# A change to a kernel

A Trainium2 kernel in raw Bass. Each change is traced through the code before it is run; then its result is given, and at the end why.

## The inputs

From the reference program:

~~~python
D_MODEL = 1024
BATCH = 1
SEQ = 2048
DEPTH = 1
DEC_BATCH = 8
DEC_SEQ = 8
PAST_LEN = 4096
PAGE_SIZE = 128
HD = 64
N_ATT_HEADS = D_MODEL // 128
ATT_WIDTH = N_ATT_HEADS * HD
MLSTM_HEADS = 4
MLSTM_WIDTH = D_MODEL - ATT_WIDTH
MLSTM_HD = MLSTM_WIDTH // MLSTM_HEADS
ROT_DIM = HD // 4
ROPE_THETA = 500000.0
DILATED = ((128, 1), (512, 4), (2048, 16))
MAX_WINDOW = 2048
BLOCK = 128
CONV_W = 4
CHUNK = 128
D_FF = 4 * D_MODEL
EPS = 1e-6
IN_SIZES = (ATT_WIDTH, ATT_WIDTH, ATT_WIDTH, 2 * MLSTM_WIDTH, MLSTM_WIDTH, MLSTM_WIDTH, 2 * MLSTM_HEADS)
IN_COLS = sum(IN_SIZES)
IN_SPLITS = tuple(int(s) for s in np.cumsum(IN_SIZES)[:-1])
kernel_name = 'dilated_swa_mlstm_hybrid_step'
_drawn_inputs = setup_inputs
def setup_inputs(seed: int = 0) -> dict:
    key = jax.random.key(seed)
    ks = jax.random.split(key, 20)
    nrm = jax.random.normal
    wb = min(MAX_WINDOW, PAST_LEN)
    f_bias = jnp.linspace(3.0, 6.0, MLSTM_HEADS, dtype=jnp.float32)[None, :] + 0.1 * nrm(ks[9], (DEPTH, MLSTM_HEADS))
    i_bias = 0.1 * nrm(ks[10], (DEPTH, MLSTM_HEADS))
    return {
        'x_prompt': nrm(ks[0], (BATCH, SEQ, D_MODEL), jnp.float32),
        'x_sample': nrm(ks[1], (DEC_BATCH, DEC_SEQ, D_MODEL), jnp.float32),
        'cache_win_k': nrm(ks[2], (DEPTH, DEC_BATCH, wb, N_ATT_HEADS, HD), jnp.float32),
        'cache_win_v': nrm(ks[3], (DEPTH, DEC_BATCH, wb, N_ATT_HEADS, HD), jnp.float32),
        'state_conv': nrm(ks[4], (DEPTH, DEC_BATCH, CONV_W - 1, 2 * MLSTM_WIDTH), jnp.float32),
        'state_C': 0.2 * nrm(ks[5], (DEPTH, DEC_BATCH, MLSTM_HEADS, MLSTM_HD, MLSTM_HD), jnp.float32),
        'state_n': 0.2 * nrm(ks[6], (DEPTH, DEC_BATCH, MLSTM_HEADS, MLSTM_HD), jnp.float32),
        'state_m': jax.random.uniform(ks[7], (DEPTH, DEC_BATCH, MLSTM_HEADS), jnp.float32, 0.0, 4.0),
        'norm1_g': 1.0 + 0.01 * nrm(ks[8], (DEPTH, D_MODEL)),
        'w_in': nrm(ks[11], (DEPTH, D_MODEL, IN_COLS)) * D_MODEL ** -0.5,
        'b_gate': jnp.concatenate([i_bias, f_bias], axis=-1),
        'w_conv': nrm(ks[12], (DEPTH, CONV_W, 2 * MLSTM_WIDTH)) * CONV_W ** -0.5,
        'b_conv': 0.01 * nrm(ks[13], (DEPTH, 2 * MLSTM_WIDTH)),
        'mh_norm_g': 1.0 + 0.01 * nrm(ks[14], (DEPTH, MLSTM_WIDTH)),
        'w_out': nrm(ks[15], (DEPTH, D_MODEL, D_MODEL)) * D_MODEL ** -0.5,
        'norm2_g': 1.0 + 0.01 * nrm(ks[16], (DEPTH, D_MODEL)),
        'w_up': nrm(ks[17], (DEPTH, D_MODEL, D_FF)) * D_MODEL ** -0.5,
        'w_down': nrm(ks[18], (DEPTH, D_FF, D_MODEL)) * D_FF ** -0.5,
        'norm_f_g': 1.0 + 0.01 * nrm(ks[19], (D_MODEL,)),
    }
def setup_inputs(seed=0):
    import zlib
    import numpy as np
    out = dict(_drawn_inputs(seed))
    spreads = {}
    factors = {'norm1_g': 2.942,
     'mh_norm_g': 45.689,
     'norm2_g': 32.355,
     'norm_f_g': 32.677,
     'b_conv': 8.0}
    for name, (base, spread) in spreads.items():
        noise = np.random.default_rng([zlib.crc32(name.encode()), seed]).standard_normal(out[name].shape)
        drawn = base * np.exp(spread * noise) if base else spread * noise
        out[name] = __import__('jax').numpy.asarray(drawn.astype(out[name].dtype))
    for name, factor in factors.items():
        out[name] = (out[name] * factor).astype(out[name].dtype)
    return out
~~~

## The kernel

This version passes the check below. Parts that the changes do not touch are left out, as marked.

~~~python
import itertools
import numpy as np
import concourse.bass as bass
from concourse import mybir
from contextlib import ExitStack
F32 = mybir.dt.float32
F32R = mybir.dt.float32r
BF16 = mybir.dt.bfloat16
ALU = mybir.AluOpType
ACT = mybir.ActivationFunctionType
AX = mybir.AxisListType
P = 128
D = 1024
KC = D // P
SEQ = 2048
DEC_B, DEC_T = 8, 8
NS = DEC_B * DEC_T
# ... lines 18 to 20 left out
H, HD = 8, 64
AW = H * HD
ROT = HD // 4
MH, MD = 4, 128
# ... lines 25 to 28 left out
NEG = -1.0e30
NCH = SEQ // P
QK, KK, VK, OB, VB = range(5)
CONVW = 4
FRONT = 3 * KC * 512 + 2 * D + 2 * (4 + 8 * P) + 2 * (8 * P + NS)
SHARED_AT = FRONT
REC_AT = SHARED_AT + 2184
# ... lines 36 to 43 stand in the diff
        self.eng, self.sem, self.n, self.moved = eng, sem, 0, 0
    def mark(self, ins):
# ... lines 46 to 69 left out
class Norm:
# ... lines 71 to 75 left out
        self.hi, self.lo, self.tr, self.ident = hi, lo, tr, ident
        self.x_in = [sem(f"{tag}_x_in{s}") for s in range(2)]
        self.ssq, self.var, self.root, self.xn_ready, self.turned, self.hi_ready, self.lo_ready = (
            sem(f"{tag}_{n}") for n in ("ssq", "var", "root", "xn", "turned", "hi", "lo"))
    def load(self, sp, T, s, first):
        if not first:
            sp.wait_ge(self.xn_ready, T - 1)
        sp.dma_start(self.xb[:, s], self.rows_of(T)).then_inc(self.x_in[s], 16)
# ... lines 84 to 86 left out
    def act_square(self, act, T, s, half, first):
# ... lines 88 to 91 left out
        self.nc.scalar.activation(self.xn[:, s], self.xb[:, s], ACT.Square,
                                  accum_out=q[:, s, 0:1]).then_inc(self.ssq, 1)
# ... lines 94 to 151 left out
    def head_square(self, act, T):
# ... lines 153 to 155 left out
        self.nc.scalar.activation(self.junk[:, T % 2], self.head_x(T), ACT.Square,
                                  accum_out=self.stats[:, 0, T:T + 1]).then_inc(self.ssq, 1)
# ... lines 158 to 225 left out
    def pe_group(self, pe, n, after=None):
# ... lines 227 to 238 left out
        ins = nc.tensor.matmul(out, al, bh, start=False, stop=(k == n - 1))
# ... lines 240 to 249 left out
        ins = nc.tensor.matmul(out, a, bl, start=False, stop=(k == n - 1))
# ... lines 251 to 253 left out
def project(K):
    nc, sem = K.nc, K.sem
# ... lines 256 to 260 left out
    with ExitStack() as ctx:
        def sb(name, shape, dt=F32):
            return ctx.enter_context(nc.sbuf_tensor("p1_" + name, shape, dt))
# ... lines 264 to 266 left out
        def front(name, at, shape, dt=F32):
# ... lines 268 to 298 left out
        bank = [ctx.enter_context(nc.psum_tensor(f"p1_bank{i}", [P, 512], F32)) for i in range(8)]
        ident = K.ident
        wq_in, wt_in, hi_half, lo_half = sem("p1_wq_in"), sem("p1_wt_in"), sem("p1_hi_half"), sem("p1_lo_half")
        gain_in, state_in, wg_in = sem("p1_gain_in"), sem("p1_state_in"), sem("p1_wg_in")
# ... lines 303 to 501 left out
        def _(act):
# ... lines 503 to 552 left out
            def keep(g, b, t, slot):
# ... lines 554 to 560 left out
                dst = K.win[b] if b in (KK, VK) and T < SEQ // P else K.proj[b]
# ... lines 562 to 884 left out
        self.K, self.bank = K, bank
# ... lines 886 to 909 left out
        K, s, t = self.K, self.s, self.t
        RP, R = self.RP, self.R
        for kind, name in ((0, "ig"), (1, "fg")):
# ... lines 913 to 916 left out
        K, nc, s, t = self.K, self.K.nc, self.s, self.t
# ... lines 918 to 925 left out
        K, nc, s = self.K, self.K.nc, self.s
# ... lines 927 to 934 left out
        K, nc, s, t = self.K, self.K.nc, self.s, self.t
# ... lines 936 to 945 left out
        K, nc, s, t = self.K, self.K.nc, self.s, self.t
# ... lines 947 to 961 left out
        A, s, t = self.K.nc.scalar.activation, self.s, self.t
# ... lines 963 to 969 left out
        A, s, t, own = self.K.nc.scalar.activation, self.s, self.t, self.own
# ... lines 971 to 975 left out
        own.mark(A(self.WTI, self.MP, ACT.Exp, bias=self.NGT))
# ... lines 977 to 1004 left out
        K, s, RP = self.K, self.s, self.RP
# ... lines 1006 to 1013 left out
class Slots:
    BANKS = 4
    FIRST = 3
    def __init__(self):
# ... lines 1018 to 1023 left out
        self.count = len(self.sets)
        span = self.count - self.FIRST
        self.at = {}
# ... lines 1027 to 1029 left out
        order = []
# ... lines 1031 to 1037 left out
        self.place = {group: k for k, group in enumerate(order)}
        self.taken, counts = {}, {"a": 0, "d": 0}
# ... lines 1040 to 1043 left out
        self.order = order
# ... lines 1045 to 1047 left out
        kind, m = piece.rstrip("0123456789"), int(piece.lstrip("Sxinc"))
# ... lines 1049 to 1073 left out
def mix_prompt(K):
    nc, sem = K.nc, K.sem
# ... lines 1076 to 1078 left out
    T = Slots()
    with ExitStack() as ctx:
        def sb(name, shape, dt=F32):
            return ctx.enter_context(nc.sbuf_tensor("mx_" + name, shape, dt))
# ... lines 1083 to 1123 left out
        v_ready = [sem(f"mx_v_ready{a}") for a in range(3)]
# ... lines 1125 to 1161 left out
        def _(sp):
# ... lines 1163 to 1171 left out
            def load_gb(m):
                p = m % 2
                sp.dma_start(gb[:, p], K.ng_rows[MH * m:MH * (m + 1), :].partition_broadcast(P)).then_inc(gb_in[p], 16)
# ... lines 1175 to 1182 left out
            sp.dma_start(mhg[:], K.ins["mh_norm_g"].partition_broadcast(P)).then_inc(s["gain_in"], 16)
            for a in range(3):
                for n in range(LEAD[a]):
                    sp.wait_ge(v_ready[a], n + 1)
                    load_v(a, n + 1)
            for g in range(T.count + 6):
                for m in T.pieces(g - 1, "c"):
                    if m + 2 < NCH:
# ... lines 1191 to 1194 left out
                if g == T.count:
                    for a in range(3):
                        sp.wait_ge(v_ready[a], NCH)
# ... lines 1198 to 1203 stand in the diff
                    sp.dma_start(queries(K.parts[a], a, n), part[a][:, n % 2].rearrange("p h c -> p (h c)")).then_inc(part_out[a][n % 2], 16)
                    if n + LEAD[a] + 1 < NCH:
                        sp.wait_ge(v_ready[a], n + LEAD[a] + 1)
                        load_v(a, n + LEAD[a] + 1)
                if g == 20:
                    sp.wait_ge(s["staged_turned"], 2 * NCH)
                    load_keys(sp, K.k_first, K.ins["cache_kt"], 0, s["next_in"])
                    load_sample_rows(K, sp, s["next_in"])
                for m in T.pieces(g - 5, "in"):
                    sp.wait_ge(s["hb"], m + 1)
                    sp.dma_start(K.mix[m * P:(m + 1) * P, AW:D], hb[:, m % 2].rearrange("p h d -> p (h d)")).then_inc(hb_out[m % 2], 16)
# ... lines 1215 to 1217 left out
        def _(pool):
# ... lines 1219 to 1226 left out
            def values_in(a, n):
# ... lines 1228 to 1230 left out
                g_.tensor_copy(vh[a][:, n % 2, :, 0:HD], v_raw[a][:].rearrange("p (h d) -> p h d", h=H)).then_inc(v_ready[a], 1)
# ... lines 1232 to 1239 left out
            def queries_in(a, n):
                if n >= 2:
                    pool.wait_ge(s["scores"], T.last_set(n - 2, a) + 1)
# ... lines 1243 to 1248 left out
            pool.wait_ge(s["q_out"], NCH)
# ... lines 1250 to 1252 left out
            pool.wait_ge(s["gain_in"], 16)
            for g in range(T.count + 6):
                for m in T.pieces(g - 1, "in"):
# ... lines 1256 to 1262 left out
                    pool.wait_ge(s["gs"], m + 1)
                    if m:
# ... lines 1265 to 1270 stand in the diff
                        values_in(a, n + LEAD[a])
                if g < T.count and T.sets[g][1] and T.sets[g][2] == 0 and T.sets[g][0] + 1 < NCH:
                    queries_in(T.sets[g][1], T.sets[g][0] + 1)
                for m in T.pieces(g - 2, "S"):
                    if m + 1 < NCH:
# ... lines 1276 to 1283 left out
        def _(act):
# ... lines 1285 to 1290 left out
            def exps(g):
# ... lines 1292 to 1294 left out
                for half in range(2):
# ... lines 1296 to 1298 left out
                    ins.then_inc(s["exps"], 1)
            def weights(m):
# ... lines 1301 to 1303 left out
                for h in range(MH):
                    ins = A(wm[:, h], arg[:, h], ACT.Exp, bias=K.tab_p[:, 0, MH * m + h:MH * m + h + 1])
                ins.then_inc(s["wm"], 1)
            act.wait_ge(s["k_out"], NCH)
            exps(0)
            for g in range(T.count + 5):
                for m in T.pieces(g, "x"):
                    act.wait_ge(s["hh"], m)
                    for e in range(2):
# ... lines 1313 to 1316 left out
                                    scale=K.tab_p[:, 1, MH * m + h:MH * m + h + 1])
# ... lines 1318 to 1331 stand in the diff
                        act.wait_ge(s["made"], T.made(T.values(g - 2)[-1]))
# ... lines 1333 to 1338 left out
                for m in T.pieces(g - 2, "in"):
                    act.wait_ge(s["ms"], m + 1)
# ... lines 1341 to 1346 stand in the diff
            v = nc.vector
# ... lines 1348 to 1355 left out
            for n in range(NCH):
# ... lines 1357 to 1360 left out
            def maxes(g):
# ... lines 1362 to 1364 left out
                dve.wait_ge(s["scores"], g + 1)
# ... lines 1366 to 1368 left out
                table = mk[:, 2 * a + 2 - blocks if a < 2 else 4:2 * a + 2 if a < 2 else 5].rearrange("p b k -> p (b k)")
# ... lines 1370 to 1390 left out
                    taken_out(v.tensor_tensor(scT[:], rot[T.bank(("S", m, 0))][:].rearrange("p (h t) -> p h t", h=MH), wm[:], ALU.mult))
# ... lines 1392 to 1447 left out
        def _(pe):
            mm, tp = nc.tensor.matmul, nc.tensor.transpose
# ... lines 1450 to 1464 left out
            def scores(g):
# ... lines 1466 to 1537 left out
class OutHead:
    EARLY = 2
    def __init__(self, K):
        place, sem = K.place, K.sem
        self.K = K
        self.w_hi = place("out_w_hi", 0, [P, KC, D], F32R)
        at = REC_AT + -REC_AT % P
# ... lines 1545 to 1547 left out
        ma0, mb0 = place("out_ma0", at + 9776, [P, AW]), place("out_mb0", at + 10288, [P, AW])
        self.st = place("out_st", at + 10800, [P, 2, 8, 3, H])
        mb1 = place("out_mb1", SHARED_AT + 1584, [P, AW])
        at = 8192
        ma1 = place("out_ma1", LAST_AT + KT * P, [P, AW])
# ... lines 1553 to 1557 left out
        self.small = place("out_small", at + 10240, [P, 8])
        self.w_in = [sem(f"out_w_in{q}") for q in range(4)]
# ... lines 1560 to 1565 stand in the diff
            sem("out_" + n) for n in ("turned", "hi", "lo", "prod_mm", "added"))
    def load_w(self, sp, q):
        sp.dma_start(self.w_raw[:, 2 * q:2 * q + 2], self.K.ins["w_out"][:, 2 * q:2 * q + 2, :]).then_inc(self.w_in[q], 16)
    def load(self, sp, t):
        K, p, rows = self.K, t % 2, slice(t * P, (t + 1) * P)
        sp.dma_start(self.pt[p][:], K.parts[:, rows, :].rearrange("a p (h c) -> p a h c", h=H)).then_inc(self.tile_in[p], 16)
        sp.dma_start(self.mb[p][:], K.mix[rows, AW:D]).then_inc(self.tile_in[p], 16)
# ... lines 1573 to 1598 left out
    def exp(self, act, t):
        act.wait_ge(self.shifted, t + 1)
        S = self.st[:, t % 2]
        self.K.nc.scalar.activation(S[:, 1], S[:, 1], ACT.Exp).then_inc(self.exps, 1)
    def shift(self, dve, chain, t):
        v, p = self.K.nc.vector, t % 2
        neg, S = self.pt[p][:, :, :, HD + 1], self.st[:, p]
# ... lines 1606 to 1611 left out
        q, S = self.pt[p], self.st[:, p]
# ... lines 1613 to 1623 left out
        q, S = self.pt[p], self.st[:, p]
# ... lines 1625 to 1634 left out
        place, sem, nh = K.place, K.sem, self.NH
# ... lines 1636 to 1650 left out
        self.gain2 = place("mlp_gain2", at_lo + 7 * 4 * nh, [P, D])
# ... lines 1652 to 1658 left out
    def load_h(self, sp, K, slot, quarter, g, landed, q=None):
        nh, half = (4 * P, self.NH)[g], quarter // 2
        at, n = (0, nh) if q is None else (q * nh // 2, nh // 2)
# ... lines 1662 to 1668 left out
WT = 10
KT = WT + 1
OLD = WT * P
KEYS = OLD + NS
QW = 32
def sample_tables():
# ... lines 1675 to 1685 left out
    count = d16.astype(np.float32) + d4 + d1
# ... lines 1687 to 1698 left out
class Turns:
    BANKS = 3
    def __init__(self):
        order = [("q", 0, 0), ("new", 0, 0)]
# ... lines 1703 to 1707 left out
        self.place = {g: n for n, g in enumerate(order)}
        self.copied, self.count, counts, n = [], {}, {"a": 0, "d": 0}, 0
        for kind, b, i in order:
# ... lines 1711 to 1714 left out
            counts[by] += 1
            self.copied.append((by, counts[by]))
            n += 1
            self.count[kind, b, i] = n
    def bank(self, kind, b, i):
        return self.place[kind, b, i] % self.BANKS
    def turned(self, kind, b, i):
        return self.count[kind, b, i]
# ... lines 1723 to 1725 left out
        n = self.place[kind, b, i] - self.BANKS
        return self.copied[n] if n >= 0 else None
# ... lines 1728 to 1747 stand in the diff
def sample_key_columns(cache):
    p = np.arange(P)
    late = WB - 512 + 16 * (p // 4) + 8 + 2 * (p % 4)
    pos = np.concatenate([16 * p + r for r in range(8)] + [late + y for y in range(2)])
    return cache[:, pos, :].reshape(DEC_B, OLD, H // 2, P).transpose(0, 3, 2, 1)
def load_keys(sp, dst, turned, b, landed):
    sp.dma_start(dst[:], turned[b]).then_inc(landed, 16)
def load_window(sp, dst, cache, b, landed):
    sp.dma_start(dst[:, 0:8], cache[b].rearrange("(i r) c -> i r c", r=16)[:, 0:8]).then_inc(landed, 16)
    sp.dma_start(dst[:, 8:WT], cache[b, WB - 512:WB, :].rearrange("(i z a y) c -> z i a y c", z=2, a=4, y=2)[1]).then_inc(landed, 16)
# ... lines 1758 to 1763 left out
class SmallHomes:
    def __init__(self, K):
        place, at = K.place, REC_AT + MW
# ... lines 1767 to 1773 left out
    def load_arg(self, K, sp):
        for h in range(MH):
            sp.dma_start(self.arg[:, h].rearrange("p (b t) -> p b t", b=DEC_B),
                         K.ng_sample.rearrange("(b h) t -> h b t", h=MH)[h].partition_broadcast(NS)).then_inc(self.arg_in, 16)
# ... lines 1778 to 1783 left out
def mix_sample(K):
    nc, sem = K.nc, K.sem
# ... lines 1786 to 1789 left out
    T = Turns()
    with ExitStack() as ctx:
        def sb(name, shape, dt=F32):
            return ctx.enter_context(nc.sbuf_tensor("sm_" + name, shape, dt))
        O = K.out
        R = Ring()
        def homes(at, end):
            used = [at]
            def home(name, *shape):
                here, used[0] = used[0], used[0] + -(-int(np.prod(shape[1:])) // 8) * 8
                assert used[0] <= end, name
# ... lines 1801 to 1808 stand in the diff
            return ring[R.home("v", b)][1] if b else K.v_first
        home = homes(SMALL_AT, C_AT)
        vnew, knT = home("vnew", NS, AW), home("knT", P, PAIRS, NS)
        mask, mask_new = home("mask", P, OLD), home("mask_new", P, DEC_B, NS)
        osb, st = home("osb", P, DEC_B, 2 * HD), home("st", P, 2, 8)
        pr = K.place("sm_pr", 10272, [P, 2, KEYS])
        qz = K.place("sm_qz", 17408, [P, DEC_B, PAIRS, QW])
        pT = K.place("sm_pT", LAST_AT, [P, KT, P])
        qs, knew, mq, mkk, n32, Cs = K.qs, K.knew, K.mq, K.mkk, K.n32, K.Cs
        small = K.small
# ... lines 1819 to 1828 left out
        bank = K.bank
        SC, PV, ML = (3, 4), 5, (6, 7)
        OP = ML
        s = {n: sem("sm_" + n) for n in (
            "C_out", "tab_in", "new_in", "clear", "pe_ml", "act_ml", "own", "pool_own", "dC", "C_new",
            "hb_ready", "fin", "rows_out", "turned", "copied_a", "copied_d", "scores", "masked", "maxed", "exps", "inverse",
# ... lines 1835 to 1841 stand in the diff
        NML = 3
# ... lines 1843 to 1847 left out
        def mixers_stored(eng):
            for a in range(3):
                for p in range(2):
                    eng.wait_ge(K.part_out[a][p], 16 * (NCH // 2))
            for p in range(2):
                eng.wait_ge(K.hb_out[p], 16 * (NCH // 2))
        @block.sync
        def _(sp):
            def used(kind, b):
                if kind == "k":
                    sp.wait_ge(s["scores"], 4 * b + 3)
                else:
                    sp.wait_ge(s["summed"], b + 1)
            def load(kind, b):
                if R.before(kind, b):
                    used(*R.before(kind, b))
                landed = ring_in[R.home(kind, b)]
                if kind == "k":
                    load_keys(sp, kin(b), K.ins["cache_kt"], b, landed)
                else:
                    load_window(sp, vin(b), K.ins["cache_v"], b, landed)
# ... lines 1869 to 1879 stand in the diff
            sp.wait_ge(s["hb_ready"], 1)
            sp.dma_start(K.mix[S0:S0 + NS, AW:D], obs[:]).then_inc(s["fin"], 16)
# ... lines 1882 to 1887 left out
            load("k", 5)
            sp.wait_ge(s["fin"], 16 * 3)
            O.load_w(sp, 0)
            sp.wait_ge(s["C_out"], 16 * MH)
# ... lines 1892 to 1897 stand in the diff
            O.load(sp, 1)
            load("v", 5)
            O.load_x(sp, 1)
            load("k", 7)
            load("v", 6)
            load("v", 7)
            for t in range(2):
                sp.wait_ge(O.turned, t + 1)
                O.load(sp, t + 2)
# ... lines 1907 to 1941 left out
        def rows(x):
            return P if x < WT else NS
        @block.scalar
        def _(act):
            A = nc.scalar.activation
            nc.scalar.preload_act_table_set(LN_EXP)
# ... lines 1948 to 1954 stand in the diff
                A(pr[:, p], pr[:, p], ACT.Exp, bias=st[:, p, 4:5], accum_out=st[:, p, 5:6]).then_inc(s["exps"], 1)
            def probs(b):
                for i in (0, 2):
                    act.wait_ge(s["turned"], T.turned("p", b, i))
                    if i == 0 and b:
                        act.wait_ge(s["summed"], b)
                    w = min(4, WT - 4 * i)
                    A(pT[:, 4 * i:4 * i + w], bank[T.bank("p", b, i)][:, 0:w * P].rearrange("p (x r) -> p x r", x=w),
                      ACT.Copy).then_inc(s["copied_a"], 1)
            act.wait_ge(s["turned"], T.turned("q", 0, 0))
# ... lines 1965 to 1971 left out
            own.mark(A(Cs[:, :, MD:VW].rearrange("p e a -> p (e a)"), bank[ML[0]][:, 0:BH], ACT.Copy))
# ... lines 1973 to 1981 left out
            def hi(t):
# ... lines 1983 to 1988 left out
            for b in range(1, DEC_B):
                if b in (6, 7):
                    hi(b - 6)
                probs(b - 1)
                exps(b)
                if b == 2:
                    act.wait_ge(s["own"], MEAN_SQUARE)
# ... lines 1996 to 2001 stand in the diff
                if b in (5, 6):
                    O.exp(act, b - 5)
# ... lines 2004 to 2010 stand in the diff
            chain = Chain(dve, s["own"])
            def bc(ap, w):
                return ap.rearrange("p (h a) -> p h a", a=1).broadcast_to([NS, MH, w])
            def masked(b, c):
                p, n = b % 2, 4 * b + c
                w = min(512, OLD - 512 * c) if c < 3 else NS
                dve.wait_ge(s["scores"], n + 1)
                if b == 0 and c in (0, 3):
                    dve.wait_ge(s["new_in" if c else "tab_in"], 16)
                if c == 0 and b >= 2:
                    dve.wait_ge(s["turned"], T.turned("p", b - 2, 3))
                at = 512 * c if c < 3 else OLD
                table = mask[:, at:at + w] if c < 3 else mask_new[:, b]
                v.tensor_tensor_reduce(pr[:, p, at:at + w], bank[SC[n % 2]][:, 0:w], table, 1.0, 2 * NEG,
                                       ALU.add, ALU.max, st[:, p, c:c + 1]).then_inc(s["masked"], 1)
            def maxed(b):
                p = b % 2
                dve.wait_ge(s["masked"], 4 * b + 4)
# ... lines 2029 to 2039 left out
            def probs(b):
                for i in (1, 3):
                    dve.wait_ge(s["turned"], T.turned("p", b, i))
# ... lines 2043 to 2049 left out
            def second_half(b, between=None):
# ... lines 2051 to 2054 left out
                dve.wait_ge(s["exps"], b + 1)
# ... lines 2056 to 2113 left out
            def blended(t):
                O.shift(dve, O.chain, t)
                O.combine(dve, O.chain, t)
# ... lines 2117 to 2123 left out
            blended(0)
# ... lines 2125 to 2127 left out
            blended(1)
# ... lines 2129 to 2133 left out
            def last_tiles():
                blended(2)
# ... lines 2136 to 2142 stand in the diff
            mm, tp = nc.tensor.matmul, nc.tensor.transpose
            ident = K.ident
# ... lines 2145 to 2148 left out
            def scores(b, ci):
                n = 4 * b + ci
                w = min(512, OLD - 512 * ci) if ci < 3 else NS
# ... lines 2152 to 2156 left out
                ins.then_inc(s["scores"], 1)
            def first_half(b, groups=None):
                if b:
                    pe.wait_ge(ring_in[R.home("k", b)], R.landing["k", b])
                for ci in range(3):
                    if ci:
                        scores(b, ci - 1)
# ... lines 2164 to 2166 left out
                scores(b, 2)
                scores(b, 3)
            def second_half(b, between=None):
                p = b % 2
                pe.wait_ge(s["exps"], b + 1)
                for i in range(4):
                    dst = open_group("p", b, i)
                    if i < 3:
                        for k in range(min(4, WT - 4 * i)):
                            x = 4 * i + k
                            ins = tp(dst[:, P * k:P * (k + 1)], pr[:, p, P * x:P * (x + 1)], ident[:])
                    else:
                        ins = mm(dst[0:NS, 0:P], pr[:, p, OLD:KEYS], ident[:], start=True, stop=True)
                    ins.then_inc(s["turned"], 1)
                after(pe, T.out("p", b, 2))
                after(pe, T.out("p", b, 3))
                if b == 0:
                    pe.wait_ge(s["vnew_in"], 16)
# ... lines 2185 to 2188 left out
                if b:
                    pe.wait_ge(ring_in[R.home("v", b)], R.landing["v", b])
                else:
                    pe.wait_ge(K.v_first_in, 32)
# ... lines 2193 to 2243 left out
            def turn(t):
                pe.wait_ge(O.mixed, t + 1)
                for e in range(2):
                    dst = open_group("m", t, e)
# ... lines 2248 to 2271 left out
def project_out(K):
    nc, sem = K.nc, K.sem
    NP = SEQ // P
    HEAD = NP + 1
    with ExitStack() as ctx:
        O, M = K.out, K.to_mlp
        xt, xn, small, xg = O.xt, O.xn, O.small, M.xg
        bank = K.bank
        x_in = O.x_in
# ... lines 2281 to 2288 stand in the diff
        @block.sync
        def _(sp):
# ... lines 2291 to 2294 left out
            for t in range(NP + 1):
                sp.wait_ge(turned, t + 1)
                if 4 <= t + 2 < NP:
                    O.load(sp, t + 2)
# ... lines 2299 to 2305 stand in the diff
                if 1 <= t and t + 2 <= NP:
                    sp.wait_ge(ssq, t)
                    sp.wait_ge(gained, t)
# ... lines 2309 to 2316 left out
                    M.load_h(sp, K, (0, 2, 4, 5)[q], q, 0, M.h_in[q])
            sp.dma_start(M.wu_raw0[:, 0:7:2], K.ins["w_up"][0].rearrange("p (a c) -> p a c", a=4)).then_inc(M.wu_in, 16)
# ... lines 2319 to 2325 stand in the diff
                    pool.wait_ge(scaled, n)
                g.tensor_tensor(xg[:], xt[n % 3][:], M.gain2[:], ALU.mult).then_inc(gained, 1)
        @block.scalar
        def _(act):
            A = nc.scalar.activation
            nc.scalar.preload_act_table_set(LN_EXP)
            def hi(t):
                p, w = t % 2, width(t)
                act.wait_ge(turned, t + 1)
# ... lines 2335 to 2343 left out
            def norm_hi(n):
                p = (n + 1) % 2
                act.wait_ge(n_turned, n + 1)
# ... lines 2347 to 2350 left out
                ins.then_inc(n_hi, 1)
                act.wait_ge(n_hi, n + 1)
# ... lines 2353 to 2357 left out
            for t in range(NP + 3):
                if 0 <= t - 1 < HEAD:
                    n = t - 1
                    act.wait_ge(added, 2 * n + 2)
                    if n:
                        act.wait_ge(n_turned, n)
                    A(xn[:], xt[n % 3][:], ACT.Square, accum_out=small[:, 0:1]).then_inc(ssq, 1)
                if 0 <= t - 1 <= NP:
# ... lines 2366 to 2368 left out
                if 0 <= t - 1 < HEAD:
                    n = t - 1
                    act.wait_ge(var, n + 1)
# ... lines 2372 to 2378 stand in the diff
                if 0 <= t - 1 < HEAD:
                    n = t - 1
                    act.wait_ge(newton, n + 1)
                    act.wait_ge(gained, n + 1)
                    A(xn[:], xg[:], ACT.Copy, scale=small[:, 7:8]).then_inc(scaled, 1)
                if t == HEAD:
                    norm_hi(t - 2)
                if t == NP:
                    act.wait_ge(x2_out[2], 16 * 5)
                    act.wait_ge(gained, NP - 1)
                    act.wait_ge(O.mixed, NP)
# ... lines 2390 to 2395 left out
        def _(dve):
# ... lines 2397 to 2399 left out
            def lo(t):
                p, w = t % 2, width(t)
                dve.wait_ge(hi_ready, t + 1)
                for e in range(2):
                    dst = O.mT_lo[:, p, 4 * e:4 * e + 4, 0:P] if t < NP else O.mT_hi[:, p, 4 * e:4 * e + 4, NS:2 * NS]
# ... lines 2405 to 2415 left out
            def add_last():
                x, part = xt[NP % 3], slice(0, NS)
                dve.wait_ge(x_in[NP % 3], 16 * (NP // 3) + 16)
                for e in range(2):
                    dve.wait_ge(prod_mm, 2 * NP + e + 1)
# ... lines 2421 to 2431 left out
            def inverse_root(n):
                q = small
                dve.wait_ge(root, 2 * n + 2)
                chain.link(v.tensor_scalar(q[:, 5:6], q[:, 3:4], q[:, 3:4], q[:, 1:2], ALU.mult, ALU.mult))
                chain.link(v.tensor_scalar(q[:, 6:7], q[:, 5:6], -0.5, 1.5, ALU.mult, ALU.add))
                if n:
                    dve.wait_ge(scaled, n)
                v.tensor_scalar(q[:, 7:8], q[:, 6:7], q[:, 3:4], None, ALU.mult).then_inc(newton, 1)
            for t in range(NP + 2):
                if O.EARLY <= t - 1 < NP:
# ... lines 2442 to 2448 stand in the diff
                    v.tensor_scalar(small[:, 1:2], small[:, 0:1], 1.0 / D, EPS, ALU.mult, ALU.add).then_inc(var, 1)
                if 0 <= t - 1 < HEAD:
                    inverse_root(t - 1)
                if t - 1 == NP:
# ... lines 2453 to 2457 left out
                    M.own_n = up_chain.n
# ... lines 2459 to 2465 stand in the diff
                for k in {13: (0,), 14: (1,), 15: (2, 3)}.get(t, ()):
                    h_sum(k)
        @block.tensor
        def _(pe):
            def turn(t):
                p, w = t % 2, width(t)
                if t < NP:
# ... lines 2473 to 2477 left out
                if 0 <= t - 3 < HEAD:
                    pe.wait_ge(n_hi, t - 2)
# ... lines 2480 to 2483 left out
                ins.then_inc(turned, 1)
            def norm_turn(n):
                p = (n + 1) % 2
                pe.wait_ge(scaled, n + 1)
                pe.wait_ge(lo_ready, min(n + 2, NP + 1))
                if n == NP:
                    pe.wait_ge(n_hi, n - 1)
# ... lines 2491 to 2522 left out
        ins = nc.tensor.matmul(out, al, bh, start=False, stop=k == n - 1, skip_group_check=not fresh)
# ... lines 2524 to 2528 left out
def mlp(K):
    nc, sem = K.nc, K.sem
    M = K.to_mlp
# ... lines 2532 to 2544 left out
    place = K.place
# ... lines 2546 to 2551 left out
    bank = K.bank
# ... lines 2553 to 2579 left out
    mm = sem("mlp_mm")
# ... lines 2581 to 2601 left out
    order = [(0, kb, p) for kb in range(8) for p in range(4)]
# ... lines 2603 to 2606 left out
        st = Step()
        st.g, st.kb, st.p, st.kbi, st.n = g, kb, p, 8 * g + kb, len(steps)
        st.m = None if p is None else pairs
        st.mm0 = steps[-1].mm0 + (3 if steps[-1].p is None else 7) if steps else 7 * S0
        st.po0 = steps[-1].po0 + (3 if steps[-1].p is None else 7) if steps else 0
        st.prior = made_by.get((g, p))
# ... lines 2613 to 2619 left out
    for st in steps:
# ... lines 2621 to 2646 left out
        st = pair[m]
# ... lines 2648 to 2769 left out
        for st in steps:
# ... lines 2771 to 2828 left out
        for st in steps:
# ... lines 2830 to 2836 left out
        A = nc.scalar.activation
# ... lines 2838 to 2973 left out
        for st in steps:
# ... lines 2975 to 3008 left out
    def _(dve):
# ... lines 3010 to 3019 left out
        def low_of(i, g, q):
# ... lines 3021 to 3027 left out
            to, raw, hi = ((g_lo, g_raw, g_hi), (h_lo, h_raw, h_hi))[g]
# ... lines 3029 to 3185 left out
        def final_var(F, cols, count, rows=P):
# ... lines 3187 to 3197 left out
        for st in steps:
# ... lines 3199 to 3252 left out
    def _(pe):
        for s in range(S0):
# ... lines 3255 to 3258 left out
            hi, lo = ((g_hi, g_lo), (h_hi, h_lo))[g]
# ... lines 3260 to 3292 left out
        for st in steps:
# ... lines 3294 to 3328 left out
def mixers(K):
    with ExitStack() as ctx:
        def sb(name, shape):
            return ctx.enter_context(K.nc.sbuf_tensor("shared_" + name, shape, F32))
        K.k_first, K.k_second = K.place("k_first", K0_AT, [P, H // 2, OLD]), K.place("k_second", B_AT, [P, H // 2, OLD])
        K.v_first, K.Cs = K.place("v_first", V0_AT, [P, WT, AW]), K.place("sm_Cs", C0_AT, [P, DEC_B * MH, MD + 1])
        K.C = sb("C", [P, MH, MD + 1])
        K.qs, K.knew = sb("qs", [NS, AW]), sb("knew", [NS, AW])
        K.mq, K.mkk = sb("mq", [P, MH, NS]), sb("mkk", [P, MH, NS])
        K.n32 = sb("n32", [DEC_B * MH, MD])
        K.state_out, K.mix_out = K.sem("state_out"), K.sem("mix_out")
        K.small = SmallHomes(K)
        K.part_out = [[K.sem(f"mx_part_out{a}{p}") for p in range(2)] for a in range(3)]
        K.hb_out = [K.sem(f"mx_hb_out{p}") for p in range(2)]
        K.to_mlp = MlpHead(K)
        K.mlp_sems = K.sem_count()
        K.out = OutHead(K)
        K.k_second_in, K.v_first_in, K.C_in = K.sem("k_second_in"), K.sem("v_first_in"), K.sem("sm_C_in")
# ... lines 3347 to 3349 left out
        K.bank = [K.ctx.enter_context(K.nc.psum_tensor(f"bank{i}", [P, 512], F32)) for i in range(8)]
# ... lines 3351 to 3371 left out
def hybrid_step(nc, ins, outs, debug=None):
    K = Kernel()
    K.nc, K.o = nc, outs
    K.x, K.norm1_g, K.rot, K.w_gate, K.b_gate = (ins[n] for n in ("x", "norm1_g", "rot", "w_gate", "b_gate"))
    K.w_conv, K.b_conv, K.k_scale, K.state_conv = (ins[n] for n in ("w_conv", "b_conv", "k_scale", "state_conv"))
    K.w_qk, K.w_tok, K.ins = ins["w_qk"], ins["w_tok"], ins
    K.new_conv_prompt = outs["conv_prompt"].rearrange("a b w c -> (a b w) c")
    K.new_conv_sample = outs["conv_sample"].rearrange("a b w c -> (a b w) c")
    def dram(name, shape):
        kind = "ExternalOutput" if debug and name in debug else "Internal"
        return nc.dram_tensor(name, shape, F32, kind=kind).ap()
# ... lines 3383 to 3388 left out
    K.copy_cache, K.copy_pieces = copy_cache, pieces
    K.proj = dram("proj", (5, ROWS, AW))
    K.win = {KK: outs["win_k_prompt"].rearrange("a z s h d -> (a z s) (h d)"),
             VK: outs["win_v_prompt"].rearrange("a z s h d -> (a z s) (h d)")}
# ... lines 3393 to 3410 left out
    with ExitStack() as ctx:
        stage_sems = []
        def sem(name):
            stage_sems.append(nc.alloc_semaphore(name=name))
            return stage_sems[-1]
        K.sem, K.ctx = sem, ctx
        K.ident = ctx.enter_context(nc.sbuf_tensor("ident", [P, P], F32))
# ... lines 3418 to 3434 left out
        with nc.sbuf_tensor("front", [P, FRONT], F32):
# ... lines 3436 to 3501 left out
~~~

## The check

Each version is built for the chip and then run in the instruction-level simulator with its race detector on. The run must end, and the outputs must be finite and agree with the reference within bounds. A version can fail by a data race, a semaphore race, a deadlock, NaN or inf, wrong values, a read of memory that it has not written, or a refusal by the build. The simulator fills memory that was never written with NaN and refuses most reads of bytes that still belong to an earlier tile.

## Change 1, to the kernel above

~~~diff
--- before.py
+++ after.py
@@ -36,8 +36,8 @@
 REC = 11680
 TOP = REC_AT + REC
 LO_AT = 32
-K0_AT, V0_AT, C0_AT = 12288, 22656, 28288
-B_AT, A_AT, SMALL_AT, C_AT, LAST_AT = 32512, 37632, 42752, 46464, 52480
+K0_AT, V0_AT, C0_AT, GAIN_AT = 12288, 22656, 28288, 51456
+B_AT, A_AT, SMALL_AT, C_AT, LAST_AT = TOP, 37552, 42672, 46272, 52480
 LN_EXP = "natural_log_exp_and_others"
 class Chain:
     def __init__(self, eng, sem):
@@ -1198,6 +1198,7 @@
                     sp.wait_ge(s["scores"], T.count)
                     load_keys(sp, K.k_second, K.ins["cache_kt"], 1, K.k_second_in)
                     K.small.load_rows(K, sp)
+                    load_window(sp, K.v_first, K.ins["cache_v"], 0, K.v_first_in)
                 if 2 <= g < T.count + 2 and T.sets[g - 2][4]:
                     n, a = T.sets[g - 2][0:2]
                     after(sp, T.taken[T.values(g - 2)[-1]])
@@ -1265,6 +1266,11 @@
                         pool.wait_ge(s["hb"], m)
                     g_.tensor_tensor(hg[:].rearrange("p h d -> p (h d)"), hh[:].rearrange("p h d -> p (h d)"), gs[:],
                                      ALU.mult).then_inc(s["hg"], 1)
+                    if m + 1 == NCH:
+                        pool.wait_ge(s["scores"], T.count)
+                        for h in range(MH):
+                            pool.dma_start(K.Cs[:].rearrange("p (b h) c -> p b h c", h=MH)[:, :, h, 0:MD],
+                                           K.ins["state_C"][:, h].rearrange("b d e -> d b e")).then_inc(K.C_in, 16)
                 if 2 <= g < T.count + 2 and T.sets[g - 2][4]:
                     n, a = T.sets[g - 2][0:2]
                     if n + LEAD[a] < NCH:
@@ -1318,14 +1324,6 @@
                         ins.then_inc(s["taken_a"], 1)
                 if g + 1 < T.count:
                     exps(g + 1)
-                if g + 1 == T.count:
-                    act.wait_ge(s["scores"], T.count)
-                    for a in range(3):
-                        act.wait_ge(v_ready[a], NCH)
-                    for h in range(MH):
-                        act.dma_start(K.Cs[:].rearrange("p (b h) c -> p b h c", h=MH)[:, :, h, 0:MD],
-                                      K.ins["state_C"][:, h].rearrange("b d e -> d b e")).then_inc(K.C_in, 16)
-                    load_window(act, K.v_first, K.ins["cache_v"], 0, K.v_first_in)
                 if g < T.count:
                     act.wait_ge(s["made"], T.made(("pt", g, 0)))
                     if g >= 2:
@@ -1341,6 +1339,8 @@
                     A(sm[:, 3], sm[:, 2], ACT.Ln).then_inc(s["rms"], 1)
                     act.wait_ge(s["rms"], 2 * m + 1)
                     A(sm[:, 4], sm[:, 3], ACT.Exp, scale=-0.5).then_inc(s["rms"], 1)
+            for a in range(3):
+                act.wait_ge(v_ready[a], NCH)
             K.small.load_arg(K, act)
         @block.vector
         def _(dve):
@@ -1560,6 +1560,7 @@
         self.w_hi_ready = [sem(f"out_w_hi{q}") for q in range(4)]
         self.w_lo_ready = [sem(f"out_w_lo{q}") for q in range(4)]
         self.tile_in = [sem(f"out_tile_in{q}") for q in range(2)]
+        self.gain_in = sem("out_gain_in")
         self.shifted, self.exps, self.mixed, self.own = (sem("out_" + n) for n in ("shifted", "exps", "mixed", "own"))
         self.x_in = [sem(f"out_x_in{q}") for q in range(3)]
         self.turned, self.hi_ready, self.lo_ready, self.prod_mm, self.added = (
@@ -1728,20 +1729,21 @@
 class Ring:
     HOMES = 3
     def __init__(self):
-        order = [("k", 1), ("k", 2)]
-        for b in range(1, DEC_B):
-            order.append(("v", b))
-            if b + 2 < DEC_B:
-                order.append(("k", b + 2))
+        order = [("k", 1), ("k", 2), ("v", 1), ("v", 2)]
+        for b in range(4, DEC_B):
+            order += [("k", b), ("v", b - 1)]
+        order.append(("v", DEC_B - 1))
         self.order = order
         self.place = {g: n for n, g in enumerate(order)}
-        self.landing, counts = {}, [0] * self.HOMES
+        self.landing, counts = {("k", 3): 16}, [0] * self.HOMES
         for n, (kind, b) in enumerate(order):
             counts[n % self.HOMES] += 16 if kind == "k" else 32
             self.landing[kind, b] = counts[n % self.HOMES]
     def home(self, kind, b):
-        return self.place[kind, b] % self.HOMES
+        return self.HOMES if (kind, b) == ("k", 3) else self.place[kind, b] % self.HOMES
     def before(self, kind, b):
+        if (kind, b) == ("k", 3):
+            return "k", 0
         n = self.place[kind, b] - self.HOMES
         return self.order[n] if n >= 0 else None
 SAMPLE_ROWS = 5
@@ -1801,8 +1803,8 @@
                 return K.place("sm_" + name, here, list(shape))
             return home
         ring = [(K.place(f"sm_ring_k{n}", at, [P, PAIRS, OLD]), K.place(f"sm_ring_v{n}", at, [P, WT, AW]))
-                for n, at in enumerate((B_AT, A_AT, C_AT))]
-        assert B_AT + WT * AW <= A_AT and A_AT + WT * AW <= SMALL_AT and C_AT + WT * AW <= LAST_AT
+                for n, at in enumerate((B_AT, A_AT, C_AT, K0_AT))]
+        assert B_AT + WT * AW <= A_AT and A_AT + WT * AW <= SMALL_AT and C_AT + WT * AW <= GAIN_AT
         def kin(b):
             return ring[R.home("k", b)][0] if b > 1 else (K.k_first, K.k_second)[b]
         def vin(b):
@@ -1835,7 +1837,7 @@
             "summed", "o_ready", "vnew_in", "kwm", "n_turned", "n_rows", "m_turned", "m_hi", "m_lo")}
         s["arg_in"], s["ml_in"] = small.arg_in, small.ml_in
         s["C_in"] = K.C_in
-        ring_in = [K.k_second_in] + [sem(f"sm_ring_in{n}") for n in range(1, Ring.HOMES)]
+        ring_in = [K.k_second_in] + [sem(f"sm_ring_in{n}") for n in range(1, Ring.HOMES + 1)]
         copied = {"a": s["copied_a"], "d": s["copied_d"], "lo0": s["m_lo"], "lo1": O.lo_ready}
         m_turned, m_hi, m_lo = (s["m_turned"], O.turned), (s["m_hi"], O.hi_ready), (s["m_lo"], O.lo_ready)
         block = ctx.enter_context(nc.Block(no_gpsimd_drain=True))
@@ -1869,11 +1871,11 @@
             sp.dma_start(vnew[:], K.proj[VK, S0:S0 + NS, :]).then_inc(s["vnew_in"], 16)
             load("k", 2)
             load("v", 1)
+            load("k", 3)
             mixers_stored(sp)
             for kind, name in ((KK, "k"), (VK, "v")):
                 sp.dma_start(K.o[f"win_{name}_sample"][0].rearrange("b s h d -> b s (h d)")[:, WB - DEC_T:WB, :],
                              K.proj[kind, S0:S0 + NS, :].rearrange("(b t) c -> b t c", b=DEC_B)).then_inc(s["rows_out"], 16)
-            load("k", 3)
             load("v", 2)
             load("k", 4)
             load("v", 3)
@@ -1892,6 +1894,7 @@
             O.load_w(sp, 3)
             O.load(sp, 0)
             load("v", 4)
+            sp.dma_start(K.to_mlp.gain2[:], K.ins["norm2_g"].partition_broadcast(P)).then_inc(O.gain_in, 16)
             O.load_x(sp, 0)
             load("k", 6)
             sp.wait_ge(K.state_out, 16)
@@ -1948,7 +1951,6 @@
             own = Chain(act, s["act_ml"])
             act.dma_start(mask[:], K.ins["sample_mask"]).then_inc(s["tab_in"], 16)
             act.dma_start(mask_new[:], K.ins["sample_mask_new"]).then_inc(s["new_in"], 16)
-            mixers_stored(act)
             def exps(b):
                 p = b % 2
                 act.wait_ge(s["maxed"], b + 1)
@@ -1996,6 +1998,7 @@
                     own.link(A(sm[:, 3], sm[:, 2], ACT.Ln))
                     own.link(A(sm[:, 4], sm[:, 3], ACT.Exp, scale=-0.5))
                 if b == 5:
+                    mixers_stored(act)
                     act.wait_ge(s["C_new"], 12)
                     O.round(act, 2)
                     O.round(act, 3)
@@ -2004,7 +2007,6 @@
             probs(DEC_B - 1)
             O.exp(act, 2)
             hi(2)
-            O.exp(act, 3)
         @block.vector
         def _(dve):
             v = nc.vector
@@ -2136,7 +2138,6 @@
                 O.add(dve, 1, 0, bank[OP[0]][:])
                 lo(2)
                 O.add(dve, 1, 1, bank[OP[1]][:])
-                blended(3)
             second_half(7, last_tiles)
         @block.tensor
         def _(pe):
@@ -2281,8 +2282,8 @@
         rows_in = sem("out_rows_in")
         x2_out = M.x2_out
         turned, hi_ready, lo_ready, prod_mm, added = O.turned, O.hi_ready, O.lo_ready, O.prod_mm, O.added
-        gain_in, ssq, var, root, newton, gained, scaled, n_turned, n_hi = (
-            sem("out_n_" + n) for n in ("gain_in", "ssq", "var", "root", "newton", "gained", "scaled", "turned", "hi"))
+        ssq, var, root, newton, gained, scaled, n_turned, n_hi = (
+            sem("out_n_" + n) for n in ("ssq", "var", "root", "newton", "gained", "scaled", "turned", "hi"))
         block = ctx.enter_context(nc.Block(no_gpsimd_drain=True))
         def width(t):
             return P if t < NP else NS
@@ -2299,7 +2300,6 @@
                 if t == 0:
                     O.load_x(sp, 2)
                     sp.wait_ge(K.mix_out, 16 * H)
-                    sp.dma_start(M.gain2[:], K.ins["norm2_g"].partition_broadcast(P)).then_inc(gain_in, 16)
                 if t + 2 == NP:
                     sp.dma_start(O.ma[0][0:NS], K.mix[SEQ:NT, 0:AW]).then_inc(rows_in, 16)
                     sp.dma_start(O.mb[0][0:NS], K.mix[SEQ:NT, AW:D]).then_inc(rows_in, 16)
@@ -2319,7 +2319,7 @@
         @block.gpsimd
         def _(pool):
             g = nc.gpsimd
-            pool.wait_ge(gain_in, 16)
+            pool.wait_ge(O.gain_in, 16)
             for n in range(HEAD):
                 pool.wait_ge(added, 2 * n + 2)
                 if n:
@@ -2372,7 +2372,7 @@
                     A(small[:, 2:3], small[:, 1:2], ACT.Ln).then_inc(root, 1)
                     act.wait_ge(root, 2 * n + 1)
                     A(small[:, 3:4], small[:, 2:3], ACT.Exp, scale=-0.5).then_inc(root, 1)
-                if O.EARLY + 2 <= t + 2 < NP:
+                if O.EARLY < t + 2 < NP:
                     O.exp(act, t + 2)
                 if O.EARLY + 1 <= t + 1 <= NP:
                     hi(t + 1)
@@ -2442,7 +2442,7 @@
                     add(t - 1)
                 elif t - 1 == NP:
                     add_last()
-                if O.EARLY + 2 <= t + 2 < NP:
+                if O.EARLY < t + 2 < NP:
                     O.shift(dve, chain, t + 2)
                 if 0 <= t - 1 < HEAD:
                     dve.wait_ge(ssq, t)
@@ -2459,7 +2459,7 @@
                     dve.wait_ge(M.wu_t, 2)
                     dve.wait_ge(M.first_hi, 2)
                     v.tensor_tensor(M.wu_lo0[:, 0], M.wu_raw0[:, 0], M.wu_hi0[:, 0].bitcast(F32), ALU.subtract).then_inc(M.first_lo, 1)
-                if O.EARLY + 2 <= t + 2 < NP:
+                if O.EARLY < t + 2 < NP:
                     O.combine(dve, chain, t + 2)
                 if O.EARLY + 1 <= t + 1 <= NP:
                     lo(t + 1)
~~~

### Trace

1. The hunks, in order.
- Constants: GAIN_AT=51456 is new; B_AT becomes TOP, and A_AT, SMALL_AT and C_AT move down.
- `mix_prompt` SP: also loads `K.v_first`, after the `scores` and `v_ready` waits.
- `mix_prompt` Pool: loads `K.Cs`, counting on `C_in`, when `m + 1 == NCH`.
- `mix_prompt` ACT: loses both loads; its `v_ready` waits now stand before `load_arg`.
- `OutHead`: gains the semaphore `gain_in`.
- `Ring`: a new order, with ("k",3) in a fourth home and ("k",0) named as its predecessor.
- `mix_sample` ring: the fourth home sits at K0_AT, `ring_in` gets a fourth semaphore, and the assert uses GAIN_AT.
- `mix_sample` SP: `load("k", 3)` moves ahead of `mixers_stored(sp)`, and `gain2` is loaded after `load("v", 4)`.
- `mix_sample` ACT: `mixers_stored(act)` moves to b == 5, and `O.exp(act, 3)` goes; DVE loses `blended(3)`.
- `project_out`: the gain load and old semaphore go, and shift, exp and combine start at tile 3.

2. Do the moved homes fit? FRONT = 12288+2048+2056+2176 = 18568. SHARED_AT is the same, REC_AT = 20752 and TOP = 32432, in fp32 words. One home is PAIRS\*OLD = WT\*AW = 5120 words. B covers 32432..37552, which is A_AT. A covers 37552..42672, which is SMALL_AT. C covers 46272..51392, below GAIN_AT. `K.Cs` covers 28288 + 32\*129 = 32416, below B.
The small homes are 512 (`vnew`) + 256 (`knT`) + 1280 (`mask`) + 512 (`mask_new`) + 1024 (`osb`) + 16 (`st`) = 3600. C_AT − SMALL_AT = 3600, so `assert used[0] <= end` holds exactly.

3. Is the ring order consistent with the SP order? Homes run k1:0, k2:1, v1:2, v2:0, k4:1, v3:2, k5:0, v4:1, k6:2, v5:0, k7:1, v6:2, v7:0. SP issues k2, v1, k3, v2, k4, v3, k5, v4, k6, v5, k7, v6, v7. Landing counts for home 0 are k1 16, v2 48, k5 64, v5 96, v7 128. A reload of home 0 for v2 first waits `scores >= 4*1+3`, and PE reached that only after k1 had landed. One load is in flight per home, so no partial count is mixed. The fourth semaphore has only k3, landing 16. The counting closes.

4. Who else uses the bytes of the fourth home? `enumerate((B_AT, A_AT, C_AT, K0_AT))` puts `kin(3)` at 12288..17408, the bytes of `k_first`. `R.before("k", 3)` returns ("k",0), so `used` does `sp.wait_ge(s["scores"], 3)`. That covers scores(0,0..2), the reads of the old keys. The fourth block, of width NS, is the new keys; its source lines are left out, but OLD holds only 1280 columns. So reuse against `k_first` itself looks sound. `qz` begins at 17408, just past the end, and `v_first` begins at 22656.

5. Does `pr` touch that home? `pr = K.place("sm_pr", 10272, [P, 2, KEYS])` is unchanged. KEYS = 1280+64 = 1344, so `pr[:, 0]` is 10272..11616 and `pr[:, 1]` is 11616..12960. The latter overlaps the home at 12288..12960, which is 672 words on every partition: columns 672..1343 of `pr[:, 1]`, and keys 0..671 of pair 0 in `kin(3)`.
The unit needs a check. The changed assert adds WT\*AW elements straight to these offsets, and K0_AT + 5120 lands exactly on `qz`, so offsets are fp32 words for all of them.

6. How could the older code live with the overlap? There K0_AT held only k_first, for b=0. The first write to `pr[:, 1]` is masked(1, 0), and the first into the overlap is masked(1, 1), behind `dve.wait_ge(s["scores"], 6)`, after all reads of `k_first`. k3 then went to one of the three ring homes. The overlap was ordered, so the arithmetic does not contradict a passing kernel.

7. Trace of the new version around b=1. SP, once scores reaches 3 and the v1 issue is past, starts the k3 DMA writing 12288..17408. PE goes on to scores(1, ·), waiting on home 0's landing for k1. DVE runs masked(1, 1), writing `pr[:, 1, 512:1024]`, that is 12128..12640, after `scores >= 6`. Its listed waits are `scores` and, for b >= 2 and c == 0, `turned`. Neither names `ring_in[3]`. masked(1, 2) writes 12640..12896 and masked(1, 3) writes 12896..12960 likewise. ACT `exps(1)` then reads and writes `pr[:, 1]`, and PE transposes it in `second_half(1)`.

8. Does some other edge order the k3 DMA against these? The only visible wait for its landing is PE's `pe.wait_ge(ring_in[R.home("k", b)], ...)` at b=3, after the b=1 scores. In the other direction, SP waits for score 3 of b=0, not for the `pr[:, 1]` readers of b=1. `load("v", 1)` has no predecessor, so it adds no wait. A wait on SP ahead of the k3 load could delay only the start; it would have to cover the b=1 transposes to protect `pr`. The Trainium skill's DMA page says the completion semaphore is the order an author has; issuing the load earlier does not count. The pair is unordered.

9. Would a lucky schedule rescue the values? If the DMA lands first, masked(1, ·) overwrites pair 0 keys of b=3. If it lands between the mask and the transposes, the probabilities of b=1 become raw keys. Only a landing after second_half(1) would be harmless, and nothing holds it back. The race stands whichever happens.

10. The other places. `gain2` is placed by `at_lo + 7 * 4 * nh`, whose terms are left out; whether that equals 51456 cannot be confirmed. Its reader, Pool, waits `O.gain_in` 16, and the load supplies 16. Tile 3 is still loaded in `mix_sample` by `O.load(sp, t + 2)` at t=1. In `project_out`, shift, exp and combine of t + 2 = 3 run at t=1, before hi(3) and lo(3) at t=2, so each happens once.

11. `K.Cs` is now loaded by Pool after `scores >= T.count`, without a `v_ready` wait in that block. What lies under 28288..32416 in `mix_prompt` is left out, so no finding is drawn. `v_first` has the same waits on SP as it had on ACT. For `mixers_stored(act)` at b=5, the aliases of the tiles ACT writes earlier are partly left out, and that too stays open.

12. Weighing: the build's visible asserts hold and no wait cycle appears. The k3 load over `pr[:, 1]` is unordered with DVE's masked(1, 1) on 12288..12640 and with the later b=1 accesses. The race detector should meet it before any output is compared; wrong values would be the secondary effect. The forecast is a data race in `mix_sample`.

Verdict before the run: it fails with a data race (chance of passing: 4 in 100).

### Result

The version failed with a data race.

~~~text
RaceCondition: Single-core race (core 0)
WRITE(sm_pr_12324) without proper synchronization with prior op WRITE(sm_ring_k3_12316) that updates sm_ring_in3 to 16, but this WRITE only waited on sm_ring_in3 >= 0 since its last clear or decrement (16 increments before that are not counted). The prior op is SDMA packets on HWDGE queue of SP (qSPDynamicHW) engines 0,1,2,3,4,5,6,7,8,9,10,11,12,13,14,15 (#448 on engine 0).
Prior Instruction I-12341 :  SP DMACopy wait:S[sm_scores]>=3 out=[dt.float32@sm_ring_k3_12316_set:[[5120, 128], [1, 5120]]] in=[dt.float32@in_cache_kt_set+1966080:[[5120, 128], [1, 5120]]] queue=qSPDynamicHW mode=Copy oob_is_err=True cce_op=AluOpType.bypass single_packet=False ant_dge_precooked=True  update:S[sm_ring_in3]+=16
Current Instruction I-12582 : DVE TENSOR_TENSOR_REDUCE_ADD_MAX wait:S[sm_scores]>=6 out=[dt.float32@sm_pr_12324_set+1856:[[2688, 128], [1, 512]], dt.float32@sm_st_12323_set+9:[[16, 128], [1, 1]]] in=[dt.float32@bank4_set:[[512, 128], [1, 512]], dt.float32@sm_mask_12320_set+512:[[1280, 128], [1, 512]], -2000000000000000000000000000000, 1] isa_opcode=174 verify=True op_name=TENSOR_TENSOR_REDUCE_ADD_MAX rd1_en=True subdim=0 shape=CustomDveShape.TTSS imm2=0.0 row=1 perf_max=0 stateful=False 
~~~

## Trying a fix

Steps 5 to 8 found this fault: sm_pr_12324 column 1856 (DVE I-12582, masked(1, 1), scores >= 6) lies over sm_ring_k3_12316, which SP I-12341 fills after scores >= 3. With these placements kept, a repair must hold the k3 load until the transposes of b=1 have read `pr[:, 1]`.

~~~diff
--- before.py
+++ after.py
@@ -1872,5 +1872,4 @@
             load("k", 2)
             load("v", 1)
-            load("k", 3)
             mixers_stored(sp)
             for kind, name in ((KK, "k"), (VK, "v")):
@@ -1878,4 +1877,6 @@
                              K.proj[kind, S0:S0 + NS, :].rearrange("(b t) c -> b t c", b=DEC_B)).then_inc(s["rows_out"], 16)
             load("v", 2)
+            sp.wait_ge(s["turned"], T.turned("p", 1, 3))
+            load("k", 3)
             load("k", 4)
             load("v", 3)
~~~

The last turn of b=1 follows its masks and `exps`, so the load comes after every use of that half. At b=3, masked(3, 1) waits for `scores` 14, after the overlapped keys are read. No cycle appears: masked(3, 0) already needs the same turn, and v2 is issued first. The moved `mixers_stored(act)`, the Pool load of `K.Cs` and `gain2` rest on left-out homes and may hide a second race. Chance of passing: 70 in 100.

The patched version passed the check.

The run confirms that the race on `pr[:, 1]` is gone and no deadlock follows (the patched version was not run on a chip). It cures the fault. It gives up the early k3 issue: the load again follows `mixers_stored(sp)`, and now v2 too; whether the move was needed beside the wait was not tested. "column 1856" itself is word 12128, below the home; the overlap begins at column 2016. "every use of that half" holds for b=1 only.

## Why change 1 failed

Two uses of one address have to be ordered: the load comes after the last access to whatever data there is still in use, or the other tile's first write comes after the last reader of what was loaded. This holds for every placement over the address, not only for the predecessor in the ring. The change ordered the k3 load after `k_first` but not against the b=1 use of `pr[:, 1]`. Before the change, ("k", 3) used home 0 at B_AT, and the only key buffer at K0_AT was `k_first`, whose reads ended before score 6.

A chip would be exposed too (not run). By the Trainium skill's DMA page, a semaphore wait for a DMA happens on the issuing sequencer, so only SP's waits hold back the start of the k3 write, and only the full completion count shows that its data has landed. SP waited for score 3 alone, and DVE waited for no count of `sm_ring_in3`.

The trace in hindsight. The forecast was right. Steps 5 to 8 decided it.

Step 9 has one false phrase: "the probabilities of b=1 become raw keys". Only columns 672..1343 are hit, and a landing before `exps(1)` leaves keys that are then exponentiated. Step 7's list of DVE waits omits `tab_in` and `new_in`, which apply only at b=0.

Steps 10 and 11 left doubts resting on omitted lines: the address of `gain2`, the bytes under `K.Cs`, and the aliases behind the later `mixers_stored(act)`. The patched version keeps these three and passes, which shows them harmless in the simulator only; it does not show that `gain2` sits at 51456.

To carry over. When a DMA buffer's lifetime is extended by reusing an old address, intersect its full range with every fixed placement there, including ones the change does not touch. Then look, for each overlapping pair, for a chain of waits on completion that puts one use wholly before the other.
